# A change to a kernel

A Trainium2 kernel in Tile. Each change is traced through the code before it is run; then its result is given, and at the end why.

## The inputs

From the reference program:

~~~python
D_MODEL = 1024
BATCH = 1
SEQ = 1024
DEPTH = 2
N_HEADS_A = 8
HEAD_DIM_A = 64
KV_LATENT = 256
IDX_HEADS = 8
IDX_DIM = 64
TOPK_MAX = 256
Q_BLOCK = 128
SSM_D_INNER = 1024
SSM_HEADS = 16
SSM_HEAD_DIM = SSM_D_INNER // SSM_HEADS
SSM_GROUPS = 2
SSM_STATE = 128
SSM_CONV = 4
SSM_CHUNK = 128
SC_WIDTH = D_MODEL
SC_CONV = 3
D_FF = -(-8 * D_MODEL // (3 * 256)) * 256
EPS = 1e-6
A_SIZES = (N_HEADS_A * HEAD_DIM_A, KV_LATENT, IDX_HEADS * IDX_DIM, IDX_DIM, IDX_HEADS)
B_SIZES = (SSM_D_INNER, SSM_D_INNER + 2 * SSM_GROUPS * SSM_STATE, SSM_HEADS)
D_IN_EVEN = sum(A_SIZES) + sum(B_SIZES)
D_OUT_EVEN = N_HEADS_A * HEAD_DIM_A + SSM_D_INNER
kernel_name = "hybrid_dsa_ssd_shortconv_trunk"
_drawn_inputs = setup_inputs
def setup_inputs(seed: int = 0) -> dict:
    key = jax.random.key(seed)
    ks = jax.random.split(key, 32)
    def nrm(k, shape, fan_in):
        return jax.random.normal(k, shape, jnp.float32) * (fan_in ** -0.5)
    def gain(k, n):
        return 1.0 + 0.02 * jax.random.normal(k, (n,), jnp.float32)
    dt0 = jnp.exp(jax.random.uniform(ks[10], (SSM_HEADS,), jnp.float32, np.log(1e-3), np.log(1e-1)))
    return {
        "x": jax.random.normal(ks[0], (BATCH, SEQ, D_MODEL), jnp.float32),
        "l0_attn_norm": gain(ks[1], D_MODEL),
        "l0_in_w": nrm(ks[2], (D_MODEL, D_IN_EVEN), D_MODEL),
        "l0_kv_norm": gain(ks[3], KV_LATENT),
        "l0_w_uk": nrm(ks[4], (N_HEADS_A, HEAD_DIM_A, KV_LATENT), KV_LATENT),
        "l0_w_uv": nrm(ks[5], (N_HEADS_A, KV_LATENT, HEAD_DIM_A), KV_LATENT),
        "l0_conv_w": nrm(ks[6], (SSM_CONV, SSM_D_INNER + 2 * SSM_GROUPS * SSM_STATE), SSM_CONV),
        "l0_conv_b": 0.02 * jax.random.normal(ks[7], (SSM_D_INNER + 2 * SSM_GROUPS * SSM_STATE,), jnp.float32),
        "l0_dt_bias": dt0 + jnp.log(-jnp.expm1(-dt0)),
        "l0_A_log": jnp.log(jax.random.uniform(ks[8], (SSM_HEADS,), jnp.float32, 1.0, 16.0)),
        "l0_D": 1.0 + 0.1 * jax.random.normal(ks[9], (SSM_HEADS,), jnp.float32),
        "l0_ssm_norm": gain(ks[11], SSM_D_INNER),
        "l0_out_w": nrm(ks[12], (D_OUT_EVEN, D_MODEL), D_OUT_EVEN),
        "l0_ffn_norm": gain(ks[13], D_MODEL),
        "l0_w_gate": nrm(ks[14], (D_MODEL, D_FF), D_MODEL),
        "l0_w_up": nrm(ks[15], (D_MODEL, D_FF), D_MODEL),
        "l0_w_down": nrm(ks[16], (D_FF, D_MODEL), D_FF),
        "l1_conv_norm": gain(ks[17], D_MODEL),
        "l1_in_w": nrm(ks[18], (D_MODEL, 3 * SC_WIDTH), D_MODEL),
        "l1_conv_w": nrm(ks[19], (SC_CONV, SC_WIDTH), SC_CONV),
        "l1_out_w": nrm(ks[20], (SC_WIDTH, D_MODEL), SC_WIDTH),
        "l1_ffn_norm": gain(ks[21], D_MODEL),
        "l1_w_gate": nrm(ks[22], (D_MODEL, D_FF), D_MODEL),
        "l1_w_up": nrm(ks[23], (D_MODEL, D_FF), D_MODEL),
        "l1_w_down": nrm(ks[24], (D_FF, D_MODEL), D_FF),
        "final_norm": gain(ks[25], D_MODEL),
    }
def setup_inputs(seed=0):
    import zlib
    import numpy as np
    out = dict(_drawn_inputs(seed))
    spreads = {}
    factors = {'l0_kv_norm': 8.0,
     'l0_ssm_norm': 2.979,
     'l0_ffn_norm': 3.36,
     'l1_conv_norm': 2.775,
     'l1_ffn_norm': 5.833,
     'final_norm': 2.805}
    for name, (base, spread) in spreads.items():
        noise = np.random.default_rng([zlib.crc32(name.encode()), seed]).standard_normal(out[name].shape)
        drawn = base * np.exp(spread * noise) if base else spread * noise
        out[name] = __import__('jax').numpy.asarray(drawn.astype(out[name].dtype))
    for name, factor in factors.items():
        out[name] = (out[name] * factor).astype(out[name].dtype)
    return out
~~~

## The kernel

This version passes the check below. Parts that the changes do not touch are left out, as marked.

~~~python
from contextlib import ExitStack
import concourse.bass as bass
import concourse.tile as tile
from concourse import mybir
from concourse.masks import make_identity
from concourse._compat import with_exitstack
F32 = mybir.dt.float32
F32R = mybir.dt.float32r
BF16 = mybir.dt.bfloat16
I32 = mybir.dt.int32
AF = mybir.ActivationFunctionType
ALU = mybir.AluOpType
PSUM = bass.MemoryType.PSUM
DRAM = bass.MemoryType.DRAM
P = 128
T = 1024
D = 1024
KT = D // P
HF = 512
FF = 2816
NF = FF // P
EPS = 1e-6
NH = 8
HD = 64
CKV = 256
TOPK = 256
NB = T // P
BIG = 3.0e38
NEG = -1.0e30
def f32(ap):
    return ap.bitcast(F32)
class WStream:
    def __init__(self, nc, pool, ahead):
        self.nc, self.pool, self.ahead = nc, pool, ahead
        self.specs, self.made, self.pos = [], [], 0
    def add(self, key, pieces, nk, ncol):
        self.specs.append((key, pieces, nk, ncol))
    def _emit(self, i):
        nc = self.nc
        key, pieces, nk, ncol = self.specs[i]
        raw = self.pool.tile([P, nk, ncol], F32, name=f"wr{i}", tag="wr", bufs=3)
        for off, ap in pieces:
            n = ap.shape[1]
            nc.sync.dma_start(raw[:, :, off:off + n], ap.rearrange("(k p) m -> p k m", p=P))
        hi = self.pool.tile([P, nk, ncol], F32R, name=f"wh{i}", tag="wh", bufs=4)
        lo = self.pool.tile([P, nk, ncol], F32R, name=f"wl{i}", tag="wl", bufs=4)
        nc.scalar.copy(hi, raw)
        nc.gpsimd.tensor_tensor(lo, raw, f32(hi), op=ALU.subtract)
        self.made.append((hi, lo))
    def get(self, key):
        i = self.pos
        assert self.specs[i][0] == key, (self.specs[i][0], key)
        while len(self.made) <= min(i + self.ahead, len(self.specs) - 1):
            self._emit(len(self.made))
        self.pos += 1
        r = self.made[i]
        self.made[i] = None
        return r
class Trunk:
    def __init__(self, ctx, tc, a, out):
        self.ctx, self.tc, self.nc, self.a, self.out = ctx, tc, tc.nc, a, out
        self.n = 0
        self.cp = ctx.enter_context(tc.tile_pool(name="const", bufs=1))
        self.wp = ctx.enter_context(tc.tile_pool(name="wpool", bufs=1))
        self.sp = ctx.enter_context(tc.tile_pool(name="spool", bufs=1))
        self.pp = ctx.enter_context(tc.tile_pool(name="psum", bufs=1, space=PSUM))
        self.dp = ctx.enter_context(tc.tile_pool(name="dram", bufs=1, space=DRAM))
        self.w = WStream(self.nc, self.wp, 2)
        self.tp = None
    @staticmethod
    def zip(*gens):
        gens = list(gens)
        while gens:
            for g in list(gens):
                if next(g, 0) == 0:
                    gens.remove(g)
    def uid(self, s):
        self.n += 1
        return f"{s}_{self.n}"
    def s(self, dt=F32, shape=(P, HF), nm="s"):
        return self.sp.tile(list(shape), dt, name=self.uid(nm), tag="s", bufs=self.NS)
    def t(self, dt=F32, shape=(P, HF), nm="t"):
        if self.tp is None:
            return self.s(dt, shape, nm)
        return self.tp.tile(list(shape), dt, name=self.uid(nm), tag="t", bufs=self.NT)
    def c(self, shape, dt=F32, nm="c"):
        n = self.uid(nm)
        return self.cp.tile(list(shape), dt, name=n, tag=n)
    def sm(self, shape, dt=F32, nm="sm", bufs=3):
        return self.cp.tile(list(shape), dt, name=self.uid(nm), tag=nm, bufs=bufs)
    def ps(self, nm="ps"):
        return self.pp.tile([P, HF], F32, name=self.uid(nm), tag="ps", bufs=4)
    def mm(self, nm="mm"):
        return self.pp.tile([P, HF], F32, name=self.uid(nm), tag="mm", bufs=4)
    NS = 64
    NT = 11
    TKRATE = 1.6
    def mm3(self, out, terms):
        n = len(terms)
        for i, ((ah, al), (bh, bl)) in enumerate(terms):
            self.nc.tensor.matmul(out, ah, bh, start=i == 0, stop=False)
            self.nc.tensor.matmul(out, ah, bl, start=False, stop=False)
            self.nc.tensor.matmul(out, al, bh, start=False, stop=i == n - 1)
    def tr(self, out, in_, start):
        k = in_.shape[0]
        self.nc.tensor.matmul(out, in_, self.ident[:k, :k], is_transpose=True, start=True, stop=True)
    def split(self, hi, lo, src, eng=None):
        self.nc.scalar.copy(hi, src)
        (eng or self.nc.vector).tensor_tensor(lo, src, f32(hi), op=ALU.subtract)
    def consts(self):
        nc, a = self.nc, self.a
        self.ident = self.c([P, P])
        make_identity(nc, self.ident)
        self.ones = self.c([P, P])
        nc.vector.memset(self.ones, 1.0)
        self.tri = self.c([P, P])
        nc.gpsimd.affine_select(self.tri, self.ones, pattern=[[1, P]], compare_op=ALU.is_ge,
                                fill=0.0, base=0, channel_multiplier=-1)
        self.eps = self.c([P, 1])
        nc.vector.memset(self.eps, EPS)
    def vectors(self):
        nc, a = self.nc, self.a
        rows = [("attn", a["l0_attn_norm"], 8), ("ffn0", a["l0_ffn_norm"], 8), ("conv1", a["l1_conv_norm"], 8),
                ("ffn1", a["l1_ffn_norm"], 8), ("kv", a["l0_kv_norm"], 2), ("ssm", a["l0_ssm_norm"], 8),
                ("cb", a["l0_conv_b"], 12)]
        self.vec = {}
        def load(items, n):
            st = self.s(nm="vst")
            r = 0
            for key, ap, k in items:
                nc.sync.dma_start(st[r:r + k, :P], ap)
                self.vec[key] = r
                r += k
            pt = self.ps()
            self.tr(pt[:, :n], st[:n, :P], True)
            dst = self.c([P, n])
            nc.vector.tensor_copy(dst, pt[:, :n])
            return dst
        v1 = load([(k, ap.rearrange("(k p) -> k p", p=P), n) for k, ap, n in rows], sum(r[2] for r in rows))
        self.vt = {}
        r = 0
        for k, ap, n in rows:
            self.vt[k] = v1[:, r:r + n]
            r += n
        v2 = load([("cw0", a["l0_conv_w"].rearrange("j (k p) -> (j k) p", p=P), 48),
                   ("cw1", a["l1_conv_w"].rearrange("j (k p) -> (j k) p", p=P), 24)], 72)
        self.cw0 = v2[:, 0:48].rearrange("p (j k) -> p j k", j=4)
        self.cw1 = v2[:, 48:72].rearrange("p (j k) -> p j k", j=3)
        self.Dv = self.c([P, 8])
        dsrc = a["l0_D"].rearrange("(o k two) -> two o k", two=2, o=1)
        for i in range(2):
            nc.sync.dma_start(self.Dv[64 * i:64 * i + 64], dsrc[i].to_broadcast([64, 8]))
        self.dtb = self.c([P, 16])
        nc.sync.dma_start(self.dtb, a["l0_dt_bias"].rearrange("(o k) -> o k", o=1).to_broadcast([P, 16]))
        alog = self.c([P, 16])
        nc.sync.dma_start(alog, a["l0_A_log"].rearrange("(o k) -> o k", o=1).to_broadcast([P, 16]))
        self.expA = self.c([P, 16])
        nc.scalar.activation(self.expA, alog, AF.Exp)
    def plan(self):
        a, w = self.a, self.w
        W = a["l0_in_w"]
        def cols(x, c0, n):
            return [(0, x[:, c0:c0 + n])]
# ... lines 164 to 174 left out
        O = a["l0_out_w"]
        for hf in range(2):
# ... lines 177 to 188 left out
    XO = [8, 10, 0, 1, 2, 3, 9, 11, 4, 5, 6, 7]
# ... lines 190 to 206 left out
    def gemm(self, W, h, hf, m=P):
        ps = self.mm()
        Wh, Wl = W
        self.mm3(ps[:m], [((Wh[:, k, :], Wl[:, k, :]), h[k][hf]) for k in range(Wh.shape[1])])
        return ps
    def first_norm(self):
        nc, a = self.nc, self.a
        x = a["x"].rearrange("o t d -> (o t) d")
        h = [[None, None] for _ in range(KT)]
        for hf in range(2):
            xt = []
            ssq = self.sm([P, 4, 2], nm="ssq")
            for tb in range(4):
                row = []
                r0 = (hf * 4 + tb) * P
                for dh in range(2):
                    st = self.s(nm="xt")
                    nc.sync.dma_start(st, x[r0:r0 + P, dh * HF:(dh + 1) * HF])
                    junk = self.ps()
                    nc.scalar.activation(junk, st, AF.Square, accum_out=ssq[:, tb, dh:dh + 1])
                    row.append(st)
                xt.append(row)
            tot = self.sm([P, 4], nm="tot")
            nc.vector.tensor_add(tot, ssq[:, :, 0], ssq[:, :, 1])
            nc.scalar.activation(tot, tot, AF.Sqrt, bias=self.eps, scale=1.0 / D)
            rs = self.sm([P, 4], nm="rs")
            nc.vector.reciprocal(rs, tot)
            for tb in range(4):
                for dh in range(2):
                    nc.vector.tensor_scalar(xt[tb][dh], xt[tb][dh], rs[:, tb:tb + 1], None, op0=ALU.mult)
            for k in range(KT):
                pt = self.ps()
                for tb in range(4):
                    self.tr(pt[:, tb * P:(tb + 1) * P], xt[tb][k // 4][:, (k % 4) * P:(k % 4 + 1) * P], tb == 0)
                hi, lo = self.s(F32R, nm="hh"), self.s(F32R, nm="hl")
                wv = self.vt["attn"][:, k:k + 1]
                nc.scalar.activation(hi, pt, AF.Identity, scale=wv)
                nc.vector.scalar_tensor_tensor(lo, pt, wv, f32(hi), op0=ALU.mult, op1=ALU.subtract)
                h[k][hf] = (hi, lo)
        return h
    def misc(self, h):
        nc = self.nc
        W = self.w.get("misc")
        self.kd = []
        self.iw = self.c([P, NB, 8])
        self.dt = self.c([P, NB, 16])
        for hf in range(2):
            ps = self.gemm(W, h, hf, 88)
            kH, kL = self.s(F32R, nm="kH"), self.s(F32R, nm="kL")
            m = self.t(nm="misc")
            nc.scalar.copy(m[:88], ps[:88])
            nc.scalar.copy(kH[0:64], ps[0:64])
            nc.vector.tensor_tensor(kL[0:64], ps[0:64], f32(kH[0:64]), op=ALU.subtract)
            nc.sync.dma_start(f32(kH[64:128]), f32(kH[0:64]))
            nc.sync.dma_start(f32(kL[64:128]), f32(kL[0:64]))
            self.kd.append((kH, kL))
            pt = self.ps()
            for tb in range(4):
                self.tr(pt[:, tb * 88:(tb + 1) * 88], m[:88, tb * P:(tb + 1) * P], tb == 0)
            pv = pt[:, :352].rearrange("p (b c) -> p b c", c=88)
            nc.vector.tensor_scalar(self.iw[:, hf * 4:hf * 4 + 4], pv[:, :, 64:72], 8.0 ** -0.5, None, op0=ALU.mult)
            nc.vector.tensor_tensor(self.dt[:, hf * 4:hf * 4 + 4], pv[:, :, 72:88],
                                    self.dtb.unsqueeze(1).to_broadcast([P, 4, 16]), op=ALU.add)
    def stack(self, ps):
        nc = self.nc
        E, O, L = self.s(F32R, nm="stE"), self.s(F32R, nm="stO"), self.t(F32R, nm="stL")
        nc.scalar.copy(E[0:64], ps[0:64])
        nc.scalar.copy(O[64:128], ps[64:128])
        nc.vector.tensor_tensor(L[0:64], ps[0:64], f32(E[0:64]), op=ALU.subtract)
        nc.vector.tensor_tensor(L[64:128], ps[64:128], f32(O[64:128]), op=ALU.subtract)
        nc.sync.dma_start(f32(E[64:128]), f32(L[0:64]))
        nc.sync.dma_start(f32(O[0:64]), f32(L[64:128]))
        return E, O
    OFF = [sum((i + 1) * P for i in range(b)) for b in range(NB + 1)]
    def scores(self, h):
        nc = self.nc
        for j in range(4):
            W = self.w.get(("iq", j))
# ... lines 285 to 306 left out
    def blk(self, b):
        return self.sc[:, self.OFF[b]:self.OFF[b + 1]]
    def causal_fill(self, b, fill):
        d = self.sc[:, self.OFF[b] + b * P:self.OFF[b + 1]]
        self.nc.gpsimd.affine_select(d, d, pattern=[[-1, P]], compare_op=ALU.is_ge, fill=fill,
                                     base=0, channel_multiplier=1)
    def mslot(self, b):
        key = b if b in (7, 3) else max(b, 6 - b)
        if key not in self.mtile:
            self.mtile[key] = self.s(BF16, (P, T), nm="mask")
        n = (b + 1) * P
        return self.mtile[key][:, :n] if b == key else self.mtile[key][:, T - n:]
    def topk(self):
# ... lines 320 to 350 left out
        for bs, (cnt, kk, sgn, m) in zip(sets, st):
# ... lines 352 to 354 left out
            for i, b in enumerate(bs):
                n = (b + 1) * P
                X = self.blk(b)
# ... lines 358 to 363 left out
                pre = self.scp.tile([P, T], F32, name=self.uid("pre"), tag="pre", bufs=1)
# ... lines 365 to 374 left out
    def count(self, x, thr, op, out):
        n = x.shape[1]
        junk = self.junk[self.njunk % len(self.junk)]
        self.njunk += 1
        self.nc.vector.tensor_scalar(junk[:, :n], x, thr, 0.0, op0=op, op1=ALU.add, accum_out=out)
# ... lines 380 to 401 left out
    def dt_stage(self):
        nc = self.nc
        S = [P, P]
        x = self.dt.rearrange("p c h -> p (c h)")
        ax = self.t(shape=S)
        nc.vector.scalar_tensor_tensor(ax, x, -1.0, x, op0=ALU.mult, op1=ALU.max)
        u = self.t(shape=S)
        nc.scalar.activation(u, ax, AF.Exp, scale=-1.0)
        r = self.t(shape=S)
        nc.vector.tensor_scalar(ax, u, 2.0, None, op0=ALU.add)
        nc.vector.reciprocal(r, ax)
        z = self.t(shape=S)
        nc.vector.tensor_tensor(z, u, r, op=ALU.mult)
        nc.vector.tensor_tensor(ax, z, z, op=ALU.mult)
        nc.vector.tensor_scalar(u, ax, 1.0 / 15.0, None, op0=ALU.mult)
        for k in (13, 11, 9, 7, 5, 3):
            nc.vector.scalar_tensor_tensor(u, u, 1.0 / k, ax, op0=ALU.add, op1=ALU.mult)
        nc.vector.scalar_tensor_tensor(u, u, 1.0, z, op0=ALU.add, op1=ALU.mult)
        nc.vector.tensor_scalar(u, u, 2.0, None, op0=ALU.mult)
        nc.vector.scalar_tensor_tensor(x, x, 0.0, u, op0=ALU.max, op1=ALU.add)
        aa = self.t(shape=(P, NB, 16))
        nc.vector.scalar_tensor_tensor(aa, self.dt, -1.0, self.expA.unsqueeze(1).to_broadcast([P, NB, 16]),
                                       op0=ALU.mult, op1=ALU.mult)
        av = aa.rearrange("p c h -> p (c h)")
        pa = self.ps()
        nc.tensor.matmul(pa[:, :P], self.tri, av, start=True, stop=True)
        self.acs = self.c([P, NB, 16])
        acs = self.acs.rearrange("p c h -> p (c h)")
        nc.vector.tensor_copy(acs, pa[:, :P])
        pt = self.ps()
        nc.tensor.matmul(pt[:, :P], self.ones, av, start=True, stop=True)
        self.de = self.c([P, NB, 16])
        de = self.de.rearrange("p c h -> p (c h)")
        nc.vector.tensor_tensor(de, pt[:, :P], acs, op=ALU.subtract)
        nc.scalar.activation(de, de, AF.Exp)
        self.cd = self.c([P, NB, 16])
        nc.scalar.activation(self.cd.rearrange("p c h -> p (c h)"), pt[:, :P], AF.Exp)
        pb = self.ps()
        self.tr(pb[:, :P], acs, True)
        at = self.t(shape=S)
        nc.vector.tensor_copy(at, pb[:, :P])
        self.d_acs = self.dp.tile([P, P], F32, name="d_acs")
        nc.sync.dma_start(self.d_acs, at)
    def inproj_rest(self, h, side):
        nc = self.nc
        self.d_x = self.dp.tile([1536, T], F32, name="d_x")
        self.tail = self.c([P, 12, 3])
        self.d_z = self.dp.tile([1024, T], F32, name="d_z")
        self.d_q = [self.dp.tile([512, T], F32, name=f"d_q{i}") for i in range(2)]
        for j in self.XO:
            W = self.w.get(("xbc", j))
            for hf in range(2):
                ps = self.gemm(W, h, hf)
                r = self.s(nm="raw")
                nc.scalar.copy(r, ps)
                nc.sync.dma_start(self.d_x[j * P:(j + 1) * P, hf * HF:(hf + 1) * HF], r)
                if hf == 0:
                    nc.scalar.copy(self.tail[:, j], r[:, HF - 3:])
            side(1.0)
        for j in range(4):
            W = self.w.get(("q", j))
            for hf in range(2):
                ps = self.gemm(W, h, hf)
                hi, lo = self.s(F32R, nm="qh"), self.s(F32R, nm="ql")
                self.split(hi, lo, ps)
                for t, d in ((hi, self.d_q[0]), (lo, self.d_q[1])):
                    nc.sync.dma_start(d[j * P:(j + 1) * P, hf * HF:(hf + 1) * HF], f32(t))
            side(1.0)
        ck = [[None, None], [None, None]]
        for j in range(2):
            W = self.w.get(("ckv", j))
            for hf in range(2):
                ps = self.gemm(W, h, hf)
                r = self.s(nm="ckv")
                nc.scalar.copy(r, ps)
                ck[j][hf] = r
            side(1.0)
        while side(9.0):
            pass
        self.dt_stage()
        self.xbc = [{j: self.xbc_conv(j, 0) for j in self.XO}]
        for j in range(8):
            W = self.w.get(("z", j))
            for hf in range(2):
                ps = self.gemm(W, h, hf)
                r = self.s(nm="zs")
                nc.scalar.activation(r, ps, AF.Silu)
                nc.sync.dma_start(self.d_z[j * P:(j + 1) * P, hf * HF:(hf + 1) * HF], r)
        return ck
    def conv(self, acc, src, w, K, tail):
        nc = self.nc
        for s in range(1, K):
            wk = w[:, K - 1 - s]
            nc.vector.scalar_tensor_tensor(acc[:, s:], src[:, :HF - s], wk, acc[:, s:], op0=ALU.mult, op1=ALU.add)
            if tail is not None:
                nc.vector.scalar_tensor_tensor(acc[:, :s], tail[:, K - 1 - s:], wk, acc[:, :s],
                                               op0=ALU.mult, op1=ALU.add)
    def xbc_conv(self, j, hf):
        nc = self.nc
        r = self.t(nm="xraw")
        nc.sync.dma_start(r, self.d_x[j * P:(j + 1) * P, hf * HF:(hf + 1) * HF])
        acc = self.s(nm="xbc")
        nc.scalar.activation(acc, r, AF.Identity, bias=self.vt["cb"][:, j:j + 1], scale=self.cw0[:, 3, j:j + 1])
        self.conv(acc, r, self.cw0[:, :, j:j + 1], 4, self.tail[:, j] if hf else None)
        nc.scalar.activation(acc, acc, AF.Silu)
        return acc
    def ssd(self):
        self.yb = [[None, None] for _ in range(KT)]
        prev = [None, None]
        q1, q2 = [], []
        for c in range(NB):
            for g in range(2):
                if c % 4 == 0:
                    for k in range(4 * g, 4 * g + 4):
                        self.yb[k][c // 4] = (self.s(F32R, nm="ybh"), self.s(F32R, nm="ybl"))
                if q2:
                    self.ssd_c(*q2.pop(0))
                q1.append(self.ssd_a(g, c, self.xbc[c // 4]))
                if len(q1) > 1:
                    q2.append(self.ssd_b(prev, *q1.pop(0)))
                yield 1
        while q1 or q2:
            if q2:
                self.ssd_c(*q2.pop(0))
            if q1:
                q2.append(self.ssd_b(prev, *q1.pop(0)))
            yield 1
    @staticmethod
    def v8(ap):
        return ap.rearrange("p (h x) -> p h x", h=8)
    @staticmethod
    def v4(ap):
        return ap.rearrange("p (h x) -> p h x", h=4)
    def b8(self, tl, g, c):
        return tl[:, c, g * 8:g * 8 + 8].unsqueeze(2).to_broadcast([P, 8, 64])
    def ssd_a(self, g, c, xbc):
        nc, v4, v8 = self.nc, self.v4, self.v8
        cs = slice((c % 4) * P, (c % 4 + 1) * P)
        mm = nc.tensor.matmul
        B, C = xbc[8 + g], xbc[10 + g]
        xs = [xbc[4 * g + j][:, cs] for j in range(4)]
        r0 = c * 16 + g * 8
        pc = self.ps()
        mm(pc[:, :P], B[:, cs], C[:, cs], start=True, stop=True)
        cbm = self.sm([P, P], nm="cbm", bufs=3)
        nc.vector.tensor_tensor(cbm, pc[:, :P], self.tri, op=ALU.mult)
        M = []
        for q in range(2):
            L = self.s(nm="L")
            nc.sync.dma_start(v4(L), self.d_acs[r0 + 4 * q:r0 + 4 * q + 4].unsqueeze(0).to_broadcast([P, 4, P]))
            nc.gpsimd.tensor_tensor(v4(L), v4(L), self.acs[:, c, g * 8 + 4 * q:g * 8 + 4 * q + 4].unsqueeze(2)
                                    .to_broadcast([P, 4, P]), op=ALU.subtract)
            nc.scalar.activation(L, L, AF.Relu, scale=-1.0)
            nc.scalar.activation(L, L, AF.Exp, scale=-1.0)
            nc.vector.tensor_tensor(v4(L), v4(L), cbm.unsqueeze(1).to_broadcast([P, 4, P]), op=ALU.mult)
            M.append(L)
        px = self.ps()
        for j in range(4):
            self.tr(px[:, j * P:(j + 1) * P], xs[j], j == 0)
        xd = self.s(nm="xdt")
        nc.vector.tensor_tensor(v8(xd), v8(px), self.b8(self.dt, g, c), op=ALU.mult)
        sd = self.s(nm="sd")
        for j in range(4):
            nc.gpsimd.tensor_scalar(sd[:, j * P:(j + 1) * P], xs[j], self.Dv[:, g * 4 + j:g * 4 + j + 1], None,
                                    op0=ALU.mult)
        bt = xw = None
        if c < NB - 1:
            pb = self.ps()
            self.tr(pb[:, :P], B[:, cs], True)
            bt = self.sm([P, P], nm="bt", bufs=3)
            nc.scalar.copy(bt, pb[:, :P])
            xw = self.s(nm="xw")
            nc.gpsimd.tensor_tensor(v8(xw), v8(xd), self.b8(self.de, g, c), op=ALU.mult)
        EB = None
        if c > 0:
            EB = self.t(nm="EB")
            for e in range(2):
                nc.sync.dma_start(v4(EB)[64 * e:64 * e + 64],
                                  self.d_acs[r0:r0 + 8].rearrange("(j two) l -> two j l", two=2)[e]
                                  .unsqueeze(0).to_broadcast([64, 4, P]))
            nc.scalar.activation(EB, EB, AF.Exp)
        return g, c, C, M, xd, sd, bt, xw, EB
    def ssd_b(self, states, g, c, C, M, xd, sd, bt, xw, EB):
        nc, v4, v8 = self.nc, self.v4, self.v8
        cs = slice((c % 4) * P, (c % 4 + 1) * P)
        cl = slice(c * P, (c + 1) * P)
        mm = nc.tensor.matmul
        prev = states[g]
        py = self.mm()
        for h in range(8):
            mm(py[64 * (h % 2):64 * (h % 2) + 64, (h // 2) * P:(h // 2 + 1) * P], xd[:, h * HD:(h + 1) * HD],
               M[h // 4][:, (h % 4) * P:(h % 4 + 1) * P], start=True, stop=True)
        y = self.s(nm="y")
        if c > 0:
            po = self.mm()
            for j in range(4):
                js = slice(j * P, (j + 1) * P)
                mm(po[:, js], prev[:, js], C[:, cs], start=True, stop=True)
            nc.vector.tensor_tensor(y, po, EB, op=ALU.mult)
            nc.vector.tensor_tensor(sd, sd, y, op=ALU.add)
        nc.vector.tensor_tensor(y, py, sd, op=ALU.add)
        if c < NB - 1:
            pst = self.mm()
            mm(pst, bt, xw, start=True, stop=True)
            new = self.s(nm="st")
            if prev is None:
                nc.scalar.copy(new, pst)
            else:
                nc.gpsimd.tensor_tensor(v8(new), v8(prev), self.b8(self.cd, g, c), op=ALU.mult)
                nc.vector.tensor_tensor(new, pst, new, op=ALU.add)
            states[g] = new
        zs = self.t(nm="zsc")
        nc.sync.dma_start(v4(zs), self.d_z[g * 512:(g + 1) * 512, cl].rearrange("(j p) l -> p j l", p=P))
        nc.vector.tensor_tensor(y, y, zs, op=ALU.mult)
        nc.scalar.activation(zs, y, AF.Square)
        nc.vector.tensor_tensor(zs[:, :256], zs[:, :256], zs[:, 256:], op=ALU.add)
        nc.vector.tensor_tensor(zs[:, :P], zs[:, :P], zs[:, P:256], op=ALU.add)
        return g, c, y, zs
    def ssd_c(self, g, c, y, zs):
        nc, v4 = self.nc, self.v4
        cs = slice((c % 4) * P, (c % 4 + 1) * P)
        pn = self.ps()
        nc.tensor.matmul(pn[:, :P], self.ones, zs[:, :P], start=True, stop=True)
        rt = self.sm([P, P], nm="rt", bufs=3)
        nc.scalar.activation(rt, pn[:, :P], AF.Ln, bias=self.eps, scale=1.0 / 512)
        nc.scalar.activation(rt, rt, AF.Exp, scale=-0.5)
        nc.vector.tensor_tensor(v4(y), v4(y), rt.unsqueeze(1).to_broadcast([P, 4, P]), op=ALU.mult)
        for j in range(4):
            k = g * 4 + j
            hi, lo = self.yb[k][c // 4]
# ... lines 632 to 635 left out
    def outproj_b(self, hf):
        nc = self.nc
        x = self.a["x"].rearrange("o t d -> (o t) d")
        for j in range(8):
            Wh, Wl = self.w.get(("ob", hf, j))
            ps = self.mm()
            xt = self.s(nm="xt2")
            nc.sync.dma_start(xt.rearrange("p (b d) -> p b d", b=4),
                              x[hf * HF:(hf + 1) * HF, j * P:(j + 1) * P].rearrange("(b p) d -> p b d", p=P))
            for tb in range(4):
                nc.tensor.matmul(ps[:, tb * P:(tb + 1) * P], xt[:, tb * P:(tb + 1) * P], self.ident,
                                 is_transpose=True, start=tb == 0, stop=False)
            for k in range(KT):
                yh, yl = self.yb[k][hf]
                nc.tensor.matmul(ps, Wh[:, k], yh, start=False, stop=False)
                nc.tensor.matmul(ps, Wh[:, k], yl, start=False, stop=False)
                nc.tensor.matmul(ps, Wl[:, k], yh, start=False, stop=k == KT - 1)
            o = self.s(nm="x1")
            nc.scalar.copy(o, ps)
            nc.sync.dma_start(self.d_x1[j * P:(j + 1) * P, hf * HF:(hf + 1) * HF], o)
            yield 1
        for k in range(KT):
            self.yb[k][hf] = None
    def kv_stage(self, ck):
        nc, a = self.nc, self.a
        cn = [[None, None], [None, None]]
        for hf in range(2):
            sq = [self.s(nm="sq") for _ in range(2)]
            for k in range(2):
                nc.scalar.activation(sq[k], ck[k][hf], AF.Square)
            nc.vector.tensor_tensor(sq[0], sq[0], sq[1], op=ALU.add)
            rb = self.rsbcast(sq[0], 1.0 / CKV)
            for k in range(2):
                cn[k][hf] = self.scale_split(ck[k][hf], rb, self.vt["kv"][:, k:k + 1])
        uk = []
        for j in range(4):
            st = self.s(nm="uk")
            nc.sync.dma_start(st[:, :CKV], a["l0_w_uk"].rearrange("h d c -> (h d) c")[j * P:(j + 1) * P])
            uk.append(st)
        wk, wv = [], []
        for k in range(2):
            pt = self.ps()
            for j in range(4):
                self.tr(pt[:, j * P:(j + 1) * P], uk[j][:, k * P:(k + 1) * P], j == 0)
            hi, lo = self.s(F32R, nm="wkh"), self.s(F32R, nm="wkl")
            self.split(hi, lo, pt)
            wk.append((hi, lo))
            st = self.s(nm="uv")
            nc.sync.dma_start(st.rearrange("p (h d) -> p h d", h=8),
                              a["l0_w_uv"].rearrange("h c d -> c h d")[k * P:(k + 1) * P])
            hi, lo = self.s(F32R, nm="wvh"), self.s(F32R, nm="wvl")
            self.split(hi, lo, st)
            wv.append((hi, lo))
        self.d_k = [self.dp.tile([512, T], F32, name=f"d_k{i}") for i in range(2)]
        for j in range(4):
            js = slice(j * P, (j + 1) * P)
            for hf in range(2):
                ps = self.ps()
                self.mm3(ps, [((wk[k][0][:, js], wk[k][1][:, js]), cn[k][hf]) for k in range(2)])
                hi, lo = self.s(F32R, nm="kh"), self.s(F32R, nm="kl")
                self.split(hi, lo, ps)
                for t, d in ((hi, self.d_k[0]), (lo, self.d_k[1])):
                    nc.sync.dma_start(d[js, hf * HF:(hf + 1) * HF], f32(t))
        self.d_v = [self.dp.tile([T, 512], F32, name=f"d_v{i}") for i in range(2)]
        for sb in range(NB):
            ss = slice((sb % 4) * P, (sb % 4 + 1) * P)
            ps = self.ps()
            self.mm3(ps, [((cn[k][sb // 4][0][:, ss], cn[k][sb // 4][1][:, ss]), wv[k]) for k in range(2)])
            hi, lo = self.s(F32R, nm="vh"), self.s(F32R, nm="vl")
            self.split(hi, lo, ps)
            for t, d in ((hi, self.d_v[0]), (lo, self.d_v[1])):
                nc.sync.dma_start(d[sb * P:(sb + 1) * P], f32(t))
    def rsbcast(self, sq, scale):
        nc = self.nc
        ps = self.ps()
        nc.tensor.matmul(ps, self.ones, sq, start=True, stop=True)
        nc.scalar.activation(sq, ps, AF.Sqrt, bias=self.eps, scale=scale)
        nc.vector.reciprocal(sq, sq)
        return sq
    def scale_split(self, x, rb, wv):
        nc = self.nc
        tmp = self.t(nm="xn")
        nc.vector.tensor_tensor(tmp, x, rb, op=ALU.mult)
        hi, lo = self.s(F32R, nm="hh"), self.s(F32R, nm="hl")
        nc.scalar.activation(hi, tmp, AF.Identity, scale=wv)
        nc.vector.scalar_tensor_tensor(lo, tmp, wv, f32(hi), op0=ALU.mult, op1=ALU.subtract)
        return hi, lo
    def attention(self):
        nc = self.nc
        self.v = []
        for sb in range(NB):
            pair = []
            for d in self.d_v:
                t = self.s(F32R, nm="v")
                nc.sync.dma_start(f32(t), d[sb * P:(sb + 1) * P])
                pair.append(t)
            self.v.append(pair)
        self.ya = []
        d_rs = self.dp.tile([NH, NB, P], F32, name="d_rs")
        pend = None
        for hp in range(4):
            raw = [self.s(nm="oraw") for _ in range(2)]
            rsb = [self.t(nm="rsb") for _ in range(2)]
            for e in range(2):
                h = 2 * hp + e
                hd = self.head_load(h)
                for G in range(2):
                    pts = []
                    gens = [self.logits(h, G, hd, pts)]
                    if pend is not None:
                        gens.append(pend)
                    self.zip(*gens)
                    yield 1
                    pend = self.pv(h, G, pts, hd, raw, rsb, d_rs)
        for _ in pend:
            pass
# ... lines 752 to 755 left out
        for hf in range(2):
# ... lines 757 to 769 left out
    def logits(self, h, G, hd, pts):
        nc = self.nc
        q, kH, kL, sums = hd
        for ti in range(4):
# ... lines 774 to 795 left out
            yield 1
    def pv(self, h, G, pts, hd, raw, rsb, d_rs):
        nc = self.nc
        e = h % 2
# ... lines 800 to 828 left out
        rt = self.sm([NB, P], nm="rsT", bufs=2)
        nc.scalar.copy(rt, pr[:NB, :P])
        nc.sync.dma_start(d_rs[h], rt)
        for hf in range(2):
# ... lines 833 to 837 left out
        for hf in range(2):
# ... lines 839 to 843 left out
    def outproj_a(self):
        nc = self.nc
        self.x = [[None, None] for _ in range(KT)]
        for j in range(KT):
            for hf in range(2):
                st = self.s(nm="x")
                nc.sync.dma_start(st, self.d_x1[j * P:(j + 1) * P, hf * HF:(hf + 1) * HF])
                self.x[j][hf] = st
        U = [self.w.get(("oa", u)) for u in range(4)]
        for hf in range(2):
            for j in range(KT):
                Wh, Wl = U[j // 2]
                js = slice((j % 2) * P, (j % 2 + 1) * P)
                ps = self.mm()
                self.mm3(ps, [((Wh[:, k, js], Wl[:, k, js]), self.ya[k][hf]) for k in range(4)])
                self.resid(j, hf, ps)
    def resid(self, j, hf, ps, sq=True):
        nc = self.nc
        x = self.x[j][hf]
        nc.vector.tensor_tensor(x, ps, x, op=ALU.add)
        if sq:
            s = self.t(nm="sq")
            nc.scalar.activation(s, x, AF.Square)
            if j == 0:
                self.ssq = getattr(self, "ssq", {})
                self.ssq[hf] = s
            else:
                nc.vector.tensor_tensor(self.ssq[hf], self.ssq[hf], s, op=ALU.add)
    def norm(self, key):
        h = [[None, None] for _ in range(KT)]
        for hf in range(2):
            rb = self.rsbcast(self.ssq[hf], 1.0 / D)
            for k in range(KT):
                h[k][hf] = self.scale_split(self.x[k][hf], rb, self.vt[key][:, k:k + 1])
        return h
    def ffn(self, ly, h, chunks, final):
        nc = self.nc
        f = 0
        for ci, nf in enumerate(chunks):
            G = []
            for i in range(f, f + nf):
                Wg = self.w.get((ly, "g", i))
                Wu = self.w.get((ly, "u", i))
                row = []
                for hf in range(2):
                    pg = self.gemm(Wg, h, hf)
                    pu = self.gemm(Wu, h, hf)
                    sg = self.t(nm="sg")
                    nc.scalar.activation(sg, pg, AF.Silu)
                    nc.vector.tensor_tensor(sg, pu, sg, op=ALU.mult)
                    hi, lo = self.s(F32R, nm="gh"), self.s(F32R, nm="gl")
                    self.split(hi, lo, sg)
                    row.append((hi, lo))
                G.append(row)
            last = ci == len(chunks) - 1
            if last and final:
                self.down_final(ly, f, nf, G)
            elif last:
                U = [self.w.get((ly, "d", ci, u)) for u in range(4)]
                for hf in range(2):
                    for j in range(KT):
                        self.down(U[j // 2], j, hf, G, True)
            else:
                for u in range(4):
                    W = self.w.get((ly, "d", ci, u))
                    for j in (2 * u, 2 * u + 1):
                        for hf in range(2):
                            self.down(W, j, hf, G, False)
            f += nf
    def down(self, W, j, hf, G, sq):
        Wh, Wl = W
        js = slice((j % 2) * P, (j % 2 + 1) * P)
        ps = self.ps()
        self.mm3(ps, [((Wh[:, i, js], Wl[:, i, js]), G[i][hf]) for i in range(len(G))])
        self.resid(j, hf, ps, sq)
    def down_final(self, ly, f, nf, G):
        nc = self.nc
        U = [self.w.get((ly, "dt", i)) for i in range(f, f + nf)]
        fn = []
        for dh in range(2):
            t = self.t(nm="fn")
            nc.sync.dma_start(t, self.a["final_norm"].rearrange("(o d) -> o d", o=1)[:, dh * HF:(dh + 1) * HF]
                              .to_broadcast([P, HF]))
            fn.append(t)
        out = self.out.rearrange("o t d -> (o t) d")
        for tb in range(NB):
            hf, ts = tb // 4, slice((tb % 4) * P, (tb % 4 + 1) * P)
            pd = [self.ps(), self.ps()]
            ss = self.sm([P, 2], nm="fss", bufs=2)
            for dh in range(2):
                ds = slice(dh * HF, (dh + 1) * HF)
                for k in range(4):
                    nc.tensor.matmul(pd[dh][:, k * P:(k + 1) * P], self.x[dh * 4 + k][hf][:, ts], self.ident,
                                     is_transpose=True, start=k == 0, stop=False)
                for i in range(nf):
                    Wh, Wl = U[i]
                    gh, gl = G[i][hf]
                    nc.tensor.matmul(pd[dh], gh[:, ts], Wh[:, 0, ds], start=False, stop=False)
                    nc.tensor.matmul(pd[dh], gh[:, ts], Wl[:, 0, ds], start=False, stop=False)
                    nc.tensor.matmul(pd[dh], gl[:, ts], Wh[:, 0, ds], start=False, stop=i == nf - 1)
                jk = self.s(nm="jk")
                nc.scalar.activation(jk, pd[dh], AF.Square, accum_out=ss[:, dh:dh + 1])
            r = self.sm([P, 1], nm="fr", bufs=2)
            nc.vector.tensor_tensor(r, ss[:, 0:1], ss[:, 1:2], op=ALU.add)
            nc.scalar.activation(r, r, AF.Sqrt, bias=self.eps, scale=1.0 / D)
            nc.vector.reciprocal(r, r)
            for dh in range(2):
                o = self.s(nm="o")
                nc.vector.scalar_tensor_tensor(o, pd[dh], r, fn[dh], op0=ALU.mult, op1=ALU.mult)
                nc.sync.dma_start(out[tb * P:(tb + 1) * P, dh * HF:(dh + 1) * HF], o)
    def layer1(self, h):
        nc = self.nc
        d_x2 = self.dp.tile([D, T], F32, name="d_x2")
        for j in range(KT):
            for hf in range(2):
                nc.sync.dma_start(d_x2[j * P:(j + 1) * P, hf * HF:(hf + 1) * HF], self.x[j][hf])
        ys = []
        for j in range(KT):
            Wc, Wv, Wb = (self.w.get((n, j)) for n in ("c", "v", "b"))
            u = []
            for hf in range(2):
                pc = self.gemm(Wc, h, hf)
                pv = self.gemm(Wv, h, hf)
                s = self.s(nm="u")
                nc.scalar.copy(s, pc)
                nc.vector.tensor_tensor(s, pv, s, op=ALU.mult)
                u.append(s)
            accs = []
            for hf in range(2):
                acc = self.t(nm="cacc")
                nc.scalar.activation(acc, u[hf], AF.Copy, scale=self.cw1[:, 2, j:j + 1])
                accs.append(acc)
            for hf in range(2):
                self.conv(accs[hf], u[hf], self.cw1[:, :, j:j + 1], 3, u[0][:, HF - 2:] if hf else None)
            row = []
            for hf in range(2):
                pb = self.gemm(Wb, h, hf)
                nc.vector.tensor_tensor(accs[hf], pb, accs[hf], op=ALU.mult)
                hi, lo = self.s(F32R, nm="yh"), self.s(F32R, nm="yl")
                self.split(hi, lo, accs[hf], nc.gpsimd)
                row.append((hi, lo))
            ys.append(row)
        for j in range(KT):
            for hf in range(2):
                st = self.s(nm="x")
                nc.sync.dma_start(st, d_x2[j * P:(j + 1) * P, hf * HF:(hf + 1) * HF])
                self.x[j][hf] = st
        for j0 in (0, 4):
            U = [self.w.get(("o1", j)) for j in range(j0, j0 + 4)] if j0 else None
            if j0 == 0:
                for j in range(4):
                    W = self.w.get(("o1", j))
                    for hf in range(2):
                        self.resid(j, hf, self.gemm(W, ys, hf))
            else:
                for hf in range(2):
                    for j in range(4):
                        self.resid(4 + j, hf, self.gemm(U[j], ys, hf))
    def run(self):
        tc = self.tc
        self.plan()
        self.consts()
        self.vectors()
        scope = ExitStack()
        self.scp = scope.enter_context(tc.tile_pool(name="scores", bufs=1))
        self.sc = self.scp.tile([P, self.OFF[NB]], F32, name="sc")
        h = self.first_norm()
        self.misc(h)
        self.scores(h)
        tk = self.topk()
        left, acc = [True], [0.0]
        def side(k):
            acc[0] += k * self.TKRATE
            while left[0] and acc[0] >= 1.0:
                acc[0] -= 1.0
                if next(tk, 0) == 0:
                    left[0] = False
            return left[0]
        ck = self.inproj_rest(h, side)
        self.xbc.append({j: self.xbc_conv(j, 1) for j in self.XO})
        self.kv_stage(ck)
        del h
        scope.close()
        self.tp = self.ctx.enter_context(tc.tile_pool(name="tpool", bufs=1))
        self.d_x1 = self.dp.tile([D, T], F32, name="d_x1")
        ssd = self.ssd()
        for _ in range(11):
            next(ssd)
        self.zip(ssd, self.outproj_b(0))
        self.zip(self.outproj_b(1))
        self.zip(self.attention())
        self.outproj_a()
        self.ffn("l0", self.norm("ffn0"), self.CH0, False)
        self.layer1(self.norm("conv1"))
        self.ffn("l1", self.norm("ffn1"), self.CH1, True)
@with_exitstack
def trunk_kernel(ctx: ExitStack, tc: tile.TileContext, args: dict, out: bass.AP):
    Trunk(ctx, tc, args, out).run()
_INS = ["x", "l0_attn_norm", "l0_in_w", "l0_kv_norm", "l0_w_uk", "l0_w_uv", "l0_conv_w", "l0_conv_b",
        "l0_dt_bias", "l0_A_log", "l0_D", "l0_ssm_norm", "l0_out_w", "l0_ffn_norm", "l0_w_gate",
        "l0_w_up", "l0_w_down", "l1_conv_norm", "l1_in_w", "l1_conv_w", "l1_out_w", "l1_ffn_norm",
        "l1_w_gate", "l1_w_up", "l1_w_down", "final_norm"]
_OUTS = [((1, 1024, 1024), "float32")]
def kernel(**inputs):
    import numpy as _np
    import concourse.bacc as _bacc
    import concourse.tile as _tile
    from concourse import mybir as _mybir
    from concourse.bass_utils import run_bass_kernel_spmd as _run
    nc = _bacc.Bacc("TRN2", target_bir_lowering=False, num_devices=1)
    arrays, args = {}, {}
    for name in _INS:
        v = _np.ascontiguousarray(inputs[name])
        arrays[f"in_{name}_dram"] = v
        args[name] = nc.dram_tensor(f"in_{name}_dram", v.shape, _mybir.dt.from_np(v.dtype), kind="ExternalInput").ap()
    shape, dtype = _OUTS[0]
    out = nc.dram_tensor("out_0_dram", shape, _mybir.dt.from_np(_np.dtype(dtype)), kind="ExternalOutput").ap()
# ... lines 1061 to 1065 left out
~~~

## The check

Each version is built for the chip and then run in the instruction-level simulator with its race detector on. The run must end, and the outputs must be finite and agree with the reference within bounds. A version can fail by a data race, a semaphore race, a deadlock, NaN or inf, wrong values, a read of memory that it has not written, or a refusal by the build. The simulator fills memory that was never written with NaN and refuses most reads of bytes that still belong to an earlier tile. Tile gives a tile its slot at its first write; tiles of one tag take their slots in the order in which the code first writes them, while other ready work may be reordered; a deadlock over slots is found when the kernel is built. The race detector takes semaphore waits and drains, with what follows from them, as order. Queue order serves between TensorE's matmuls and transposes, except in the row-tile case below; on another engine it does not order a compute instruction's write after an earlier compute instruction's read, whatever the distance. It also counts as data races, when nothing orders them, two engines on one PSUM bank and 32-partition quadrant, reads included; two matmuls from different row tiles of one tiling mode into one bank and quadrant; and two Pool instructions in which different Q7 cores both read or both write the same 16 partitions, the cores being counted from each operand's start partition. A wait on an engine's compute instruction covers its earlier compute instructions. Most reads of SBUF or PSUM bytes last written under another tensor's name are refused, padding included.

## Change 1, to the kernel above

~~~diff
--- before.py
+++ after.py
@@ -80,9 +80,13 @@
     def s(self, dt=F32, shape=(P, HF), nm="s"):
         return self.sp.tile(list(shape), dt, name=self.uid(nm), tag="s", bufs=self.NS)
     def t(self, dt=F32, shape=(P, HF), nm="t"):
-        if self.tp is None:
+        if self.NT == 0:
             return self.s(dt, shape, nm)
         return self.tp.tile(list(shape), dt, name=self.uid(nm), tag="t", bufs=self.NT)
+    def x_(self, dt=F32, nm="x"):
+        return self.tp.tile([P, HF], dt, name=self.uid(nm), tag="x", bufs=4)
+    def r_(self, dt=F32, nm="r"):
+        return self.tp.tile([P, HF], dt, name=self.uid(nm), tag="r", bufs=3)
     def c(self, shape, dt=F32, nm="c"):
         n = self.uid(nm)
         return self.cp.tile(list(shape), dt, name=n, tag=n)
@@ -92,8 +96,8 @@
         return self.pp.tile([P, HF], F32, name=self.uid(nm), tag="ps", bufs=4)
     def mm(self, nm="mm"):
         return self.pp.tile([P, HF], F32, name=self.uid(nm), tag="mm", bufs=4)
-    NS = 64
-    NT = 11
+    NS = 58
+    NT = 0
     TKRATE = 1.6
     def mm3(self, out, terms):
         n = len(terms)
@@ -452,7 +456,7 @@
             W = self.w.get(("xbc", j))
             for hf in range(2):
                 ps = self.gemm(W, h, hf)
-                r = self.s(nm="raw")
+                r = self.x_(nm="raw")
                 nc.scalar.copy(r, ps)
                 nc.sync.dma_start(self.d_x[j * P:(j + 1) * P, hf * HF:(hf + 1) * HF], r)
                 if hf == 0:
@@ -462,7 +466,7 @@
             W = self.w.get(("q", j))
             for hf in range(2):
                 ps = self.gemm(W, h, hf)
-                hi, lo = self.s(F32R, nm="qh"), self.s(F32R, nm="ql")
+                hi, lo = self.x_(F32R, nm="qh"), self.x_(F32R, nm="ql")
                 self.split(hi, lo, ps)
                 for t, d in ((hi, self.d_q[0]), (lo, self.d_q[1])):
                     nc.sync.dma_start(d[j * P:(j + 1) * P, hf * HF:(hf + 1) * HF], f32(t))
@@ -479,12 +483,14 @@
         while side(9.0):
             pass
         self.dt_stage()
-        self.xbc = [{j: self.xbc_conv(j, 0) for j in self.XO}]
+        self.xbc = [{}, {}]
+        for g in range(2):
+            self.xbc_half(g, 0)
         for j in range(8):
             W = self.w.get(("z", j))
             for hf in range(2):
                 ps = self.gemm(W, h, hf)
-                r = self.s(nm="zs")
+                r = self.x_(nm="zs")
                 nc.scalar.activation(r, ps, AF.Silu)
                 nc.sync.dma_start(self.d_z[j * P:(j + 1) * P, hf * HF:(hf + 1) * HF], r)
         return ck
@@ -496,9 +502,12 @@
             if tail is not None:
                 nc.vector.scalar_tensor_tensor(acc[:, :s], tail[:, K - 1 - s:], wk, acc[:, :s],
                                                op0=ALU.mult, op1=ALU.add)
+    def xbc_half(self, g, hf):
+        for j in (8 + g, 10 + g, 4 * g, 4 * g + 1, 4 * g + 2, 4 * g + 3):
+            self.xbc[hf][j] = self.xbc_conv(j, hf)
     def xbc_conv(self, j, hf):
         nc = self.nc
-        r = self.t(nm="xraw")
+        r = self.r_(nm="xraw")
         nc.sync.dma_start(r, self.d_x[j * P:(j + 1) * P, hf * HF:(hf + 1) * HF])
         acc = self.s(nm="xbc")
         nc.scalar.activation(acc, r, AF.Identity, bias=self.vt["cb"][:, j:j + 1], scale=self.cw0[:, 3, j:j + 1])
@@ -519,6 +528,8 @@
                 q1.append(self.ssd_a(g, c, self.xbc[c // 4]))
                 if len(q1) > 1:
                     q2.append(self.ssd_b(prev, *q1.pop(0)))
+                    if q2[-1][1] == 3:
+                        self.xbc_half(q2[-1][0], 1)
                 yield 1
         while q1 or q2:
             if q2:
@@ -543,7 +554,7 @@
         r0 = c * 16 + g * 8
         pc = self.ps()
         mm(pc[:, :P], B[:, cs], C[:, cs], start=True, stop=True)
-        cbm = self.sm([P, P], nm="cbm", bufs=3)
+        cbm = self.sm([P, P], nm="cbm", bufs=2)
         nc.vector.tensor_tensor(cbm, pc[:, :P], self.tri, op=ALU.mult)
         M = []
         for q in range(2):
@@ -560,7 +571,7 @@
             self.tr(px[:, j * P:(j + 1) * P], xs[j], j == 0)
         xd = self.s(nm="xdt")
         nc.vector.tensor_tensor(v8(xd), v8(px), self.b8(self.dt, g, c), op=ALU.mult)
-        sd = self.s(nm="sd")
+        sd = self.t(nm="sd")
         for j in range(4):
             nc.gpsimd.tensor_scalar(sd[:, j * P:(j + 1) * P], xs[j], self.Dv[:, g * 4 + j:g * 4 + j + 1], None,
                                     op0=ALU.mult)
@@ -568,7 +579,7 @@
         if c < NB - 1:
             pb = self.ps()
             self.tr(pb[:, :P], B[:, cs], True)
-            bt = self.sm([P, P], nm="bt", bufs=3)
+            bt = self.sm([P, P], nm="bt", bufs=2)
             nc.scalar.copy(bt, pb[:, :P])
             xw = self.s(nm="xw")
             nc.gpsimd.tensor_tensor(v8(xw), v8(xd), self.b8(self.de, g, c), op=ALU.mult)
@@ -591,7 +602,7 @@
         for h in range(8):
             mm(py[64 * (h % 2):64 * (h % 2) + 64, (h // 2) * P:(h // 2 + 1) * P], xd[:, h * HD:(h + 1) * HD],
                M[h // 4][:, (h % 4) * P:(h % 4 + 1) * P], start=True, stop=True)
-        y = self.s(nm="y")
+        y = self.t(nm="y")
         if c > 0:
             po = self.mm()
             for j in range(4):
@@ -622,7 +633,7 @@
         cs = slice((c % 4) * P, (c % 4 + 1) * P)
         pn = self.ps()
         nc.tensor.matmul(pn[:, :P], self.ones, zs[:, :P], start=True, stop=True)
-        rt = self.sm([P, P], nm="rt", bufs=3)
+        rt = self.sm([P, P], nm="rt", bufs=2)
         nc.scalar.activation(rt, pn[:, :P], AF.Ln, bias=self.eps, scale=1.0 / 512)
         nc.scalar.activation(rt, rt, AF.Exp, scale=-0.5)
         nc.vector.tensor_tensor(v4(y), v4(y), rt.unsqueeze(1).to_broadcast([P, 4, P]), op=ALU.mult)
@@ -639,7 +650,7 @@
         for j in range(8):
             Wh, Wl = self.w.get(("ob", hf, j))
             ps = self.mm()
-            xt = self.s(nm="xt2")
+            xt = self.x_(nm="xt2")
             nc.sync.dma_start(xt.rearrange("p (b d) -> p b d", b=4),
                               x[hf * HF:(hf + 1) * HF, j * P:(j + 1) * P].rearrange("(b p) d -> p b d", p=P))
             for tb in range(4):
@@ -650,7 +661,7 @@
                 nc.tensor.matmul(ps, Wh[:, k], yh, start=False, stop=False)
                 nc.tensor.matmul(ps, Wh[:, k], yl, start=False, stop=False)
                 nc.tensor.matmul(ps, Wl[:, k], yh, start=False, stop=k == KT - 1)
-            o = self.s(nm="x1")
+            o = self.x_(nm="x1")
             nc.scalar.copy(o, ps)
             nc.sync.dma_start(self.d_x1[j * P:(j + 1) * P, hf * HF:(hf + 1) * HF], o)
             yield 1
@@ -891,7 +902,8 @@
                     sg = self.t(nm="sg")
                     nc.scalar.activation(sg, pg, AF.Silu)
                     nc.vector.tensor_tensor(sg, pu, sg, op=ALU.mult)
-                    hi, lo = self.s(F32R, nm="gh"), self.s(F32R, nm="gl")
+                    alloc = self.t if hf else self.s
+                    hi, lo = alloc(F32R, nm="gh"), alloc(F32R, nm="gl")
                     self.split(hi, lo, sg)
                     row.append((hi, lo))
                 G.append(row)
@@ -1006,6 +1018,7 @@
         self.vectors()
         scope = ExitStack()
         self.scp = scope.enter_context(tc.tile_pool(name="scores", bufs=1))
+        self.tp = scope.enter_context(tc.tile_pool(name="tpool1", bufs=1))
         self.sc = self.scp.tile([P, self.OFF[NB]], F32, name="sc")
         h = self.first_norm()
         self.misc(h)
@@ -1020,11 +1033,12 @@
                     left[0] = False
             return left[0]
         ck = self.inproj_rest(h, side)
-        self.xbc.append({j: self.xbc_conv(j, 1) for j in self.XO})
         self.kv_stage(ck)
         del h
         scope.close()
-        self.tp = self.ctx.enter_context(tc.tile_pool(name="tpool", bufs=1))
+        scope = ExitStack()
+        self.tp = scope.enter_context(tc.tile_pool(name="tpool2", bufs=1))
+        self.NT = 11
         self.d_x1 = self.dp.tile([D, T], F32, name="d_x1")
         ssd = self.ssd()
         for _ in range(11):
@@ -1032,6 +1046,9 @@
         self.zip(ssd, self.outproj_b(0))
         self.zip(self.outproj_b(1))
         self.zip(self.attention())
+        scope.close()
+        self.tp = self.ctx.enter_context(tc.tile_pool(name="tpool3", bufs=1))
+        self.NT = 18
         self.outproj_a()
         self.ffn("l0", self.norm("ffn0"), self.CH0, False)
         self.layer1(self.norm("conv1"))
~~~

### Trace

1. The hunks in order, with what each touches.
 - `t()` now tests `self.NT == 0`. `x_` (tag "x", 4 slots) and `r_` (tag "r", 3 slots) are added on `self.tp`.
 - `NS` goes from 64 to 58 and `NT` starts at 0.
 - `raw`, `qh`/`ql`, `zs`, `xt2` and `x1` move from "s" to "x". `xraw` moves to "r".
 - The second half of `xbc` is built group by group inside `ssd`.
 - `cbm`, `bt` and `rt` go from 3 buffers to 2. `sd` and `y` move to `t()`.
 - The ffn G pairs of half 1 move to `t()`.
 - `run` opens tpool1, tpool2 (`NT` 11) and tpool3 (`NT` 18). `layer1`, `norm` and `scale_split` have no hunk.

2. Names and pools. `self.tp` is bound to tpool1 before `first_norm`, and `x_`/`r_` are first called in `inproj_rest`. While `NT` is 0, `t()` returns `s()`, as it did when `tp` was None. `vectors` runs before tpool1 exists and calls only `s`. After the second `scope.close()`, `ssq` tiles come from `resid` in `outproj_a`, which is already under tpool3. The printed tpool2 tiles of tag "t" (`y`, `sd`, `zs`, `EB`, `rsb`) belong to ssd and attention, both traced in full before the close. Lines 839 to 843, where `self.ya` is filled, are left out.

3. Space, phase 2, in bytes. If the weight tiles are 4096 each (`plan` is left out), 11 take 45056. "s" takes 58·2048 = 118784, and t, x and r take 18·2048 = 36864, for a sum of 200704.
 - Named constants: ident, ones and tri 1536; eps 32; v1 (54 columns) 224; v2 288; Dv 32; dtb, alog and expA 192; iw 256; dt, acs, de and cd 2048; tail 160. Sum 4768.
 - Small tags: ssq, tot and rs 288; cbm, bt and rt 3072; rsT 1024; fss and fr 128. Sum 4512.
 - Total 209984 against about 208 KiB, so about 2,800 remain for tiles on unseen lines. The old total by the same count was 198656 + 9280 + 1536 = 209472, so growth is 512 bytes.
 - Phase 1 has sc 18432 + pre 4096 + x 8192 + r 6144 = 36864, the same. Phase 3 has 18·2048 = 36864, the same. The printed lines show no overflow, though the hidden tiles leave the total open.

4. Is `xbc[1]` filled before `ssd_a` reads it? Number the trips n = 2c+g. Trip n does `ssd_a(n)` and `ssd_b(n-1)`. `ssd_b` returns `(g, c, y, zs)`, so `q2[-1][1]` is c.
 - Trip 7 finishes b of (g0, c3) and calls `xbc_half(0, 1)`, writing keys 8, 10, 0 to 3. Trip 8 reads exactly those.
 - Trip 8 then finishes (g1, c3) and writes 9, 11, 4 to 7. Trip 9 reads those.
 The `tail` tile and `d_x` were written in `inproj_rest`. The order in the code supplies every key.

5. Two buffers for `cbm`, `bt` and `rt`. `cbm` dies inside its own `ssd_a`. `bt` of trip n is read in `ssd_b` at trip n+1, after `bt` of trip n+1 is made, so two are live. `bt` of n+2 comes after that read. `rt` dies inside `ssd_c`. Two slots suffice.

6. "t" in ssd, 11 slots. Live across trips are two `sd`, two `EB`, and the `y` and `zs` of one or two finished b calls. That is at most about eight.

7. "x" and "r". Each `raw` or `zs` is written, stored and released. `qh`/`ql` use two slots per half. `outproj_b` uses `xt2` and `x1`, two per trip. Each `xraw` is consumed by its own conv. Apart from the `qh`/`ql` pair, which the 4 slots hold, no holder waits for a later tile of its own tag.

8. "s" in phase 1, 58 slots. In `xbc_half(…, 0)` the holders are h 32, masks 5 (keys 7, 3, 6, 5, 4), ck 4 and xbc 12, giving 53. Adding the 4 of `kd` still gives only 57. `xraw` and `zs` no longer draw on it. The inner parts of `scores` and `topk` are left out, so their peaks cannot be formed.

9. "s" in ffn. x holds 16, h 32 and the half-0 G pairs 2 per index. The `CH0`/`CH1` lists are on omitted lines. At four indices that is 56 in "s", with eight G tiles in "t" beside two `ssq` and a passing `sg` or `sq`. Both fit. The move of half 1 to `t()` pays for the loss of six "s" slots here.

10. Is there a matching relief in `layer1`? The unchanged lines are `hi, lo = self.s(F32R, nm="yh"), self.s(F32R, nm="yl")` for each half, kept by `ys.append(row)`, and `s = self.s(nm="u")`. `norm("conv1")` returns h through `scale_split`, whose `hi, lo` are `self.s`: 8·2·2 = 32 tiles. The 16 x tiles go free after their stores to `d_x2`.
 - j = 0: h 32, two u, then four ys. At the end 36.
 - j = 3: at the end 32 + 16 = 48.
 - j = 5: at the end 32 + 24 = 56.
 - j = 6: two u bring it to 58. The convs finish and both u are released, giving 56. Half 0 writes yh and yl, giving 58. Half 1's yh needs a 59th slot.
 With 64 slots, j = 7 peaked at 32 + 28 + 2 = 62, so the old count fitted.

11. Could a slot come free for that yh? The 24 + 2 ys tiles are last read by the `o1` gemms after the j loop, and these need all of `ys` over k = 0 to 7. The 32 h tiles are read by j = 7's `Wc`, `Wv` and `Wb` gemms, so none is released before `pb` of j = 7.

12. Could j = 7's gemms be moved ahead? `gemm` takes tag "mm", 4 banks. `pc` and `pv` of both halves can fill the four. They empty only through `nc.scalar.copy(s, pc)` and the multiply into `s`, a "u" tile in tag "s". That tile's first write follows the j = 6 yh and yl in code order, so it queues behind the blocked one. `pb` of j = 7 therefore gets no bank, and h stays held. The circle closes: yh of j = 6 waits for h, h waits for `pb`, `pb` waits for `pc`/`pv`, and they wait for "u" behind yh. `accs` in "t" offers no way out.

13. Weighing. The space total rises by 512 bytes with an unseen remainder, a possible refusal only. The `xbc_half` ordering is sound. The slot cycle in `layer1` needs 60 tiles of 58, rests wholly on printed lines and holds on every schedule. The forecast is that the build finds a deadlock over tag "s" at j = 6 of `layer1`.

Verdict before the run: it deadlocks (chance of passing: 4 in 100).

### Result

The version deadlocked.

~~~text
DeadlockException: Deadlock detected!
Tile yh_2455_14445 (needed by I-14447, InstTensorCopy from kernel.py::112) is waiting for a slot of tag 's' of pool 'spool' (bufs=58); all of that tag's slots are held by hh_2311_12976, hh_2314_12982, hh_2317_12988, hh_2320_12994, hh_2323_13000, hh_2326_13006, hh_2329_13012, hh_2332_13018, hh_2336_13028, hh_2339_13034, hh_2342_13040, hh_2345_13046, hh_2348_13052, hh_2351_13058, hh_2354_13064, hh_2357_13070, hl_2312_12977, hl_2315_12983, hl_2318_12989, hl_2321_12995, hl_2324_13001, hl_2327_13007, hl_2330_13013, hl_2333_13019, hl_2337_13029, hl_2340_13035, hl_2343_13041, hl_2346_13047, hl_2349_1 [cut]
Tile mm_2465_14583 (needed by I-14584, InstMatmult from kernel.py::105) is waiting for a slot of tag 'mm' of pool 'psum' (bufs=4); all of that tag's slots are held by mm_2457_14467, mm_2458_14492, mm_2460_14520, mm_2461_14545.
Tile wh146_14739 (needed by I-14741, InstTensorCopy from kernel.py::47) is waiting for a slot of tag 'wh' of pool 'wpool' (bufs=4); all of that tag's slots are held by wh142_14451, wh143_14457, wh144_14463, wh145_14677.
Tile wr149_14929 (needed by I-14930, InstDMACopy from kernel.py::44) is waiting for a slot of tag 'wr' of pool 'wpool' (bufs=3); all of that tag's slots are held by wr146_14737, wr147_14801, wr148_14865.
If the tiles on a line above must be live at the same time, raise bufs= for their tag or give some of them another tag.
  line 1078, in kernel: with _tile.TileContext(nc, schedule_with_timeline_sim=True) as tc:
~~~

## Trying a fix

Steps 10 to 12 found this: `yh_2455` is half 1 of j = 6, and `mm_2465`, j = 7's first `pb`, waits behind `mm_2457` to `mm_2461`. The s-holder list is cut. A repair must take ys tiles off "s" without filling "t", which `resid` also needs.

~~~diff
--- before.py
+++ after.py
@@ -992,5 +992,6 @@
                 pb = self.gemm(Wb, h, hf)
                 nc.vector.tensor_tensor(accs[hf], pb, accs[hf], op=ALU.mult)
-                hi, lo = self.s(F32R, nm="yh"), self.s(F32R, nm="yl")
+                alloc = self.t if hf else self.s
+                hi, lo = self.s(F32R, nm="yh"), alloc(F32R, nm="yl")
                 self.split(hi, lo, accs[hf], nc.gpsimd)
                 row.append((hi, lo))
~~~

Tag "s" now carries h 32 and three ys tiles per j: 53 entering j = 7, 55 with two u, 56 at the end, so 58 suffice. Tag "t" carries eight yl, then two `cacc`, later two `ssq` and a passing `sq`: about 11 of 18. Counted in code order, moving whole half-1 pairs would come to 19. No pool grows. The remaining risk is the unseen `CH1` list and anything the simulator finds after a successful build. Chance of passing: 87 in 100.

The patched version passed the check.

The run confirms that the build completes and the outputs pass the check with `NS = 58` kept; the patched version was not run on a chip. The patch cures the fault and keeps every hunk of the change. It gives up eight of the 18 "t" slots to yl tiles. Taking ys tiles off "s" is not the only repair, as the "must" before the patch has it: the message also offers raising `bufs=` for the tag, though step 3's count leaves little room for that. By count, moving whole half-1 pairs for j below 4 would also fit, but no run tested it.

## Why change 1 failed

The rule is that the tiles of a tag that have to be live at the same time must not outnumber its `bufs`, given first writes in code order. It comes from the message and the check's description. In the passing kernel `NS = 64` protected the same lines, which the change left as they were.

On a chip. The build stops while the instructions are being ordered, so no program exists and nothing reaches a chip.

The trace in hindsight. Steps 10 to 12 decided it, and they hold. Step 13's 60 is 32 + 28, right. The failing build stopped at slots, so the hunks of steps 4 to 7 were not simulated. The patched version keeps those hunks and passes, which settles them for the check, and the space doubt of step 3 with them. Step 3 assumed 4096-byte weight tiles, and steps 2, 8 and 9 leaned on left-out lines, as they say.

To carry over. When a shared tag's `bufs` is cut, recount its live tiles in every later function that draws on it, including those without a hunk. In a loop that keeps tiles while its inputs stay held, count to the last trip.
